# A change to a kernel

A Trainium2 kernel in raw Bass. Each change is traced through the code before it is run; then its result is given, and at the end why.

## The inputs

From the reference program:

~~~python
D_MODEL = 1024
BATCH = 1
SEQ = 4096
DEPTH = 1
DEC_BATCH = 1
DEC_SEQ = 64
PAST_LEN = 4096
CHUNK = 64
RET_HEADS = 4
RET_DK = D_MODEL // 8
RET_DV = D_MODEL // 8
RET_WIDTH = RET_HEADS * RET_DV
ATT_HEAD_DIM = 64
ATT_Q_HEADS = (D_MODEL // 2) // ATT_HEAD_DIM
ATT_KV_HEADS = 2
ATT_GROUP = ATT_Q_HEADS // ATT_KV_HEADS
ATT_WIDTH = ATT_Q_HEADS * ATT_HEAD_DIM
WINDOW = 128
MIX_WIDTH = RET_WIDTH + ATT_WIDTH
IN_WIDTH = (2 * RET_HEADS * RET_DK + RET_HEADS * RET_DV + RET_WIDTH
            + ATT_WIDTH + 2 * ATT_KV_HEADS * ATT_HEAD_DIM + ATT_WIDTH)
ROPE_BASE = 10000.0
NORM_EPS = 1e-6
GN_EPS = 1e-5
kernel_name = "hymba_retention_swa_sink_stream_step"
_drawn_inputs = setup_inputs
def setup_inputs(seed: int = 0) -> dict:
    key = jax.random.key(seed)
    ks = jax.random.split(key, 16)
    f = jnp.float32
    D = D_MODEL
    x_prompt = jax.random.normal(ks[0], (BATCH, SEQ, D), f)
    x_sample = jax.random.normal(ks[1], (DEC_BATCH, DEC_SEQ, D), f)
    c_prompt = jax.random.normal(ks[2], (BATCH, D), f)
    c_sample = jax.random.normal(ks[3], (DEC_BATCH, D), f)
    state_ret = 0.5 * jax.random.normal(ks[4], (DEPTH, DEC_BATCH, RET_HEADS, RET_DK, RET_DV), f)
    cache_k = jax.random.normal(ks[5], (DEPTH, DEC_BATCH, WINDOW, ATT_KV_HEADS, ATT_HEAD_DIM), f)
    cache_v = jax.random.normal(ks[6], (DEPTH, DEC_BATCH, WINDOW, ATT_KV_HEADS, ATT_HEAD_DIM), f)
    norm_g = 1.0 + 0.02 * jax.random.normal(ks[7], (DEPTH, D), f)
    w_ada = 0.5 * jax.random.normal(ks[8], (DEPTH, D, 3 * D), f) * D ** -0.5
    b_ada = 0.01 * jax.random.normal(ks[9], (DEPTH, 3 * D), f)
    w_in = jax.random.normal(ks[10], (DEPTH, D, IN_WIDTH), f) * D ** -0.5
    sink = 0.5 * jax.random.normal(ks[11], (DEPTH, ATT_Q_HEADS), f)
    w_out = jax.random.normal(ks[12], (DEPTH, MIX_WIDTH, D), f) * MIX_WIDTH ** -0.5
    final_g = 1.0 + 0.02 * jax.random.normal(ks[13], (D,), f)
    return {"x_prompt": x_prompt, "x_sample": x_sample, "c_prompt": c_prompt, "c_sample": c_sample,
            "state_ret": state_ret, "cache_k": cache_k, "cache_v": cache_v,
            "norm_g": norm_g, "w_ada": w_ada, "b_ada": b_ada, "w_in": w_in, "sink": sink,
            "w_out": w_out, "final_g": final_g}
def setup_inputs(seed=0):
    import zlib
    import numpy as np
    out = dict(_drawn_inputs(seed))
    spreads = {}
    factors = {'sink': 38.765, 'final_g': 7.524}
    for name, (base, spread) in spreads.items():
        noise = np.random.default_rng([zlib.crc32(name.encode()), seed]).standard_normal(out[name].shape)
        drawn = base * np.exp(spread * noise) if base else spread * noise
        out[name] = __import__('jax').numpy.asarray(drawn.astype(out[name].dtype))
    for name, factor in factors.items():
        out[name] = (out[name] * factor).astype(out[name].dtype)
    return out
~~~

## The kernel

This version passes the check below. Parts that the changes do not touch are left out, as marked.

~~~python
from contextlib import ExitStack
import concourse.bass as bass
from concourse import mybir
F32 = mybir.dt.float32
F32R = mybir.dt.float32r
ALU = mybir.AluOpType
ACT = mybir.ActivationFunctionType
P = 128
D = 1024
KC = D // P
SEQ = 4096
NT = SEQ // P
SAMPLE = NT
HALF = P // 2
COLS = 512
RH = 4
DK = 128
HD = 64
QH = 8
IN_W = 3328
OFF_RQ, OFF_RK, OFF_RV, OFF_RG, OFF_AQ, OFF_KV, OFF_AG = 0, 512, 1024, 1536, 2048, 2560, 2816
KV = 256
NORM_EPS = 1e-6
GN_EPS = 1e-5
GAMMA = [1.0 - 2.0 ** (-5 - h) for h in range(RH)]
SCORE_SCALE = HD ** -0.5
MASKED = -1e30
def build_program(nc, x_prompt, x_sample, c_prompt, c_sample, state_ret, cache_k, cache_v, norm_g, w_ada,
# ... lines 29 to 33 left out
    with ctx:
        def sb(name, shape, dt=F32, where=ctx):
            return where.enter_context(nc.sbuf_tensor(name, shape, dt))
        def sem(name):
            return ctx.enter_context(nc.semaphore(name))
# ... lines 39 to 43 left out
        xt0 = sb("xt0", [P, D])
        ident = sb("ident", [P, P])
        small = sb("small", [P, 40])
        neg_half = small[:, 0:8]
# ... lines 48 to 107 left out
        aq_flat = aq_row[:, :, :, :].rearrange("p h e d -> p (h e d)")
        kv_rows = [sb(f"kv_row{u}", [P, 3 * P]) for u in range(2)]
        v_prev = sb("v_prev", [P, P])
        aq_t = sb("aq_t", [P, QH, P], F32R)
# ... lines 112 to 115 left out
        mask = sb("mask", [P, 2, 2 * P])
        kv_cache = sb("kv_cache", [P, 3 * P])
        tiny_b = sb("tiny_b", [P, 64])
        neg_sink = tiny_b[:, 0:8]
# ... lines 120 to 129 left out
        bank = [ctx.enter_context(nc.psum_tensor(f"bank{i}", [P, COLS], F32)) for i in range(8)]
        za0, za1, xb0, xb1, qs_b, ky_b, out_b, upd_b = bank
        swap = xb1
        x_banks = (xb0, xb1), (out_b, upd_b)
        zb0, zb1, zb2, s0_b, s1_b, t0_b, t1_b, pv_b = bank
        c_loaded, mod_loaded, tab_loaded, state_loaded = (sem(n) for n in ("c_loaded", "mod_loaded", "tab_loaded", "state_loaded"))
        stage_loaded = [sem(f"stage{n}_loaded") for n in range(4)]
# ... lines 137 to 153 left out
        state_out, wide_set, h_first = sem("state_out"), sem("wide_set"), sem("h_first")
        fixed_loaded, hb_loaded, yr_loaded, cache_loaded, newer_loaded, kv_out = (
            sem(n) for n in ("fixed_loaded", "hb_loaded", "yr_loaded", "cache_loaded", "newer_loaded", "kv_out"))
        xb_loaded = [sem(f"xb{u}_loaded") for u in range(2)]
        y_stored = [sem(f"y{u}_stored") for u in range(2)]
        b_set, b_split, bh_hi, zb_ready = (sem(n) for n in ("b_set", "b_split", "bh_hi", "zb_ready"))
        kv_done, aq_hi, aq_lo, qk_transposed, aqt_done, ak_hi, ak_lo, k_shifted, v_shifted = (
            sem(n) for n in ("kv_done", "aq_hi", "aq_lo", "qk_transposed", "aqt_done", "ak_hi", "ak_lo", "k_shifted",
                             "v_shifted"))
        sb_ready, s_masked, bias_done, sarg_done, exp_done, p_transposed, pt0_done, pt1_done, pv_ready = (
            sem(n) for n in ("sb_ready", "s_masked", "bias_done", "sarg_done", "exp_done", "p_transposed", "pt0_done",
                             "pt1_done", "pv_ready"))
        ag_tanh, ag_done, den_done, rden_done, gate_scaled, gate_turned, ya_done, ya_hi, ya_lo = (
# ... lines 167 to 178 left out
        def wait(eng, s, value):
            if not (isinstance(value, int) and value <= 0):
                eng.wait_ge(s, value)
        def phase_a_over(eng):
            eng.wait_ge(yr_done, SAMPLE + 1)
            eng.wait_ge(yr_stored, 16 * (SAMPLE + 1))
            eng.wait_ge(state_out, 32)
        def heads(ap, n=RH):
            return ap.rearrange("p (h d) -> p h d", h=n)
# ... lines 188 to 192 left out
        pieces += [("w", w_in_k[:, 4 * s:4 * s + 4, off:off + COLS], g, 4 * s)
                   for g, off in enumerate((OFF_RQ, OFF_RK, OFF_RV, OFF_RG)) for s in range(2)]
        pieces += [("gate", w_ada_k[:, 2 * s:2 * s + 2, 2 * D:3 * D]) for s in range(4)]
        N_EARLY = len(pieces)
# ... lines 197 to 203 left out
        for n in range(len(pieces)):
            s = n % 4 if n < N_EARLY else n % 2
            slot_of.append(s)
            turns[s] += len(pieces[n][1]) if isinstance(pieces[n][1], list) else 1
            turn_of.append(turns[s])
        split_pieces = [n for n, p in enumerate(pieces) if p[0] in ("w", "kv")]
        split_no = {n: i for i, n in enumerate(split_pieces)}
        ada_no = {n: i for i, n in enumerate(n for n, p in enumerate(pieces) if p[0] in ("ada", "gate"))}
        def stage_view(n):
            ap = stages[slot_of[n]]
            if pieces[n][0] == "ada":
                return ap
            width = {"w": COLS, "gate": D, "kv": KV}[pieces[n][0]]
            return ap.rearrange("p (k n) -> p k n", n=width)
        def wait_piece_used(eng, n):
            if n in split_no:
                eng.wait_ge(w_lo_done, split_no[n] + 1)
            else:
                eng.wait_ge(ada_used, ada_no[n] + 1)
        def load_piece(eng, n):
            before = [m for m in range(n) if slot_of[m] == slot_of[n]]
            if before:
                wait_piece_used(eng, before[-1])
            if isinstance(pieces[n][1], list):
                for g, src in enumerate(pieces[n][1]):
                    eng.dma_start(stage_view(n)[g * HD:(g + 1) * HD], src).then_inc(stage_loaded[slot_of[n]], 16)
            else:
                eng.dma_start(stage_view(n), pieces[n][1]).then_inc(stage_loaded[slot_of[n]], 16)
        def arrived(eng, n):
            eng.wait_ge(stage_loaded[slot_of[n]], 16 * turn_of[n])
        def part_of(n, low):
            if pieces[n][0] == "kv":
                return (wkvl if low else wkvh)[:, :, :]
            g, k = pieces[n][2:]
            return (wl if low else wh)[:, g, k:k + 4, :]
        def free_of_phase_a(eng, n):
            if n > N_EARLY:
                eng.wait_ge(za_ready, 4 * SAMPLE + pieces[n][2] + 1)
        def split_hi(act, n):
            arrived(act, n)
            free_of_phase_a(act, n)
            nc.scalar.activation(part_of(n, False), stage_view(n), ACT.Copy).then_inc(w_hi_done, 1)
        def split_lo(dve, n):
            dve.wait_ge(w_hi_done, split_no[n] + 1)
            nc.vector.tensor_tensor(part_of(n, True), stage_view(n), part_of(n, False).bitcast(F32),
                                    ALU.subtract).then_inc(w_lo_done, 1)
        FIRST_W, FIRST_GATE = KC, KC + 8
        B_KV, B_Q, B_GATE, B_OUT, B_OUT_LATE = N_EARLY, N_EARLY + 1, N_EARLY + 3, N_EARLY + 5, N_EARLY + 7
        def phase_tiles(eng, slot, last):
            slot(0, 0)
            slot(0, 1)
            with eng.Fori(1, NT // 2 - 1) as i:
                slot(i, 0)
                slot(i, 1)
            for t in range(NT - 2, last + 1):
                slot(t // 2, t % 2)
        def key_rows(rows, e):
            return rows[:, 0:2 * P].rearrange("p (g e d) -> p g e d", g=2, e=2)[:, :, e, :]
        def cached(rows, half, newer):
            at = slice(HALF * half, HALF * (half + 1))
            of = slice(HALF * newer, HALF * (newer + 1))
            keys = cache_k[of, :].rearrange("p (g d) -> p g d", g=2)
            return [(key_rows(rows, e)[at], keys) for e in range(2)] + [(rows[at, 2 * P:3 * P], cache_v[of, :])]
        def by_pairs(ap):
            return ap.rearrange("p (g j d) -> p j g d", g=2, j=4)
        def static(i):
            return isinstance(i, int)
        def pe_turns(i, t):
            return static(i) and t in (0, SAMPLE)
        @block.sync
        def _(sp):
            for c, src in enumerate((c_prompt, c_sample)):
                sp.dma_start(c_in[:, c, :], src.rearrange("b (p k) -> (b p) k", k=KC)).then_inc(c_loaded, 16)
            sp.dma_start(ident[:, :], ident_tab).then_inc(c_loaded, 16)
            sp.dma_start(xt0[:, :], x_prompt[0:P, :]).then_inc(x_loaded, 16)
            for n in range(4):
# ... lines 280 to 293 left out
            for n in range(FIRST_W + 4, FIRST_GATE):
                load_piece(sp, n)
            def load_blocks(dst, src, loaded):
                for j in range(4):
                    sp.dma_start(dst[32 * j:32 * (j + 1), :].rearrange("r (k i c) -> r k i c", i=4, c=32),
                                 src.rearrange("(i r) (k j c) -> r k i j c", r=32, j=4, c=32)[:, :, :, j, :]
                                 ).then_inc(loaded, 16)
            def slot(i, u):
# ... lines 302 to 319 left out
                if not static(i) or 1 <= t < SAMPLE:
                    wait(sp, xn_stored, 16 * t)
                    load_blocks(xp, xn_dram[t + 1], xp_loaded)
                if not pe_turns(i, t) and (not static(i) or t < SAMPLE):
                    wait(sp, q_done, t + 1)
                    sp.dma_start(q_dram[t], q_row[:, :]).then_inc(q_stored, 16)
# ... lines 326 to 377 left out
            def slot_b(i, u):
                t = 2 * i + u
                front = not static(i) or t <= SAMPLE
                if not static(i) or t >= 2:
                    wait(sp, fin_done, t - 1)
                    if static(i) and t - 2 == SAMPLE:
                        sp.dma_start(y_sample, xts[u][HALF:P, :]).then_inc(y_stored[u], 16)
                    else:
                        sp.dma_start(y_prompt[bass.ts(t - 2, P), :], xts[u][:, :]).then_inc(y_stored[u], 16)
                if static(i) and t == SAMPLE + 1:
                    sp.wait_ge(o1_read, NT)
                    sp.dma_start(out_gate[:, :], gate_dram[1:2, :].partition_broadcast(P)).then_inc(fixed_loaded, 16)
                if front:
                    if not (static(i) and t == 0):
                        wait(sp, yr_turned, t)
                        load_blocks(yr_in, yr_dram[t], yr_loaded)
                    wait(sp, y_stored[u], 16 * i)
                    if static(i) and t == SAMPLE:
                        wait(sp, pv_ready, 2 * (t - 1))
                        wait(sp, v_shifted, t - 1)
                        for dst, src in cached(kv_rows[u], 0, 1):
                            sp.dma_start(dst, src).then_inc(newer_loaded, 16)
                        sp.wait_ge(b_set, 3)
                        sp.dma_start(xts[u][HALF:P, :], x_sample).then_inc(xb_loaded[u], 16)
                    else:
                        sp.dma_start(xts[u][:, :], x_prompt[bass.ts(t, P), :]).then_inc(xb_loaded[u], 16)
                if not static(i) or 1 <= t < SAMPLE:
                    wait(sp, b_split, t + 1)
                    sp.dma_start(hf[:, :, :].rearrange("p k r -> p (k r)"), h_dram[t + 1]).then_inc(hb_loaded, 16)
                if front and not pe_turns(i, t):
                    wait(sp, aq_lo, t + 1)
                    sp.dma_start(aq_dram[t], aq_flat.bitcast(F32)).then_inc(aq_stored, 16)
                    wait(sp, aq_stored, 16 * t)
                    load_blocks(aq_flat.bitcast(F32), aq_dram[t], aq_loaded)
                if static(i) and t == 0:
                    for half in range(2):
                        for dst, src in cached(kv_cache, half, 0):
                            sp.dma_start(dst, src).then_inc(cache_loaded, 16)
                if static(i) and t in (NT - 1, SAMPLE):
                    sp.wait_ge(kv_done, t + 1)
                    if t == SAMPLE:
                        sp.wait_ge(newer_loaded, 3 * 16)
                    k_new, v_new = (k_prompt, v_prompt) if t == NT - 1 else (k_sample, v_sample)
                    sp.dma_start(k_new.rearrange("p (g d) -> p g d", g=2), key_rows(kv_rows[u], 0)).then_inc(kv_out, 16)
                    sp.dma_start(v_new, kv_rows[u][:, 2 * P:3 * P]).then_inc(kv_out, 16)
            phase_tiles(sp, slot_b, SAMPLE + 2)
            sp.wait_ge(kv_out, 64)
# ... lines 425 to 428 left out
        def _(pool):
# ... lines 430 to 435 left out
            def prep(i, u):
                t = 2 * i + u
                wait(pool, ssq_done, t + 1)
                nc.gpsimd.tensor_tensor(meansq, ssq[:, 0:1], norm_eps, ALU.add).then_inc(rstd_mean, 1)
                wait(pool, rstd_mean, t + 1)
                wait(pool, xn_done, t)
                nc.gpsimd.tensor_tensor(rstd, meansq, neg_half[:, 0:1], ALU.pow).then_inc(rstd_done, 1)
# ... lines 443 to 463 left out
            def slot_b(i, u):
                t = 2 * i + u
                front = not static(i) or t <= SAMPLE
                back = not static(i) or 1 <= t <= SAMPLE + 1
                if front and (not static(i) or 1 <= t < SAMPLE):
                    wait(pool, sb_ready, 2 * t)
                    wait(pool, ak_hi, t)
                    wait(pool, ak_lo, t)
                    for ak in (ak_h, ak_l):
                        last = nc.gpsimd.tensor_tensor(ak[:, :, 0:P], ak[:, :, P:2 * P].bitcast(F32),
                                                       zero.unsqueeze(1).to_broadcast([P, 2, P]), ALU.add)
                    last.then_inc(k_shifted, 1)
                if front and (not static(i) or t >= 1):
                    wait(pool, pv_ready, 2 * t)
                    if static(i) and t == SAMPLE:
                        pool.wait_ge(cache_loaded, 6 * 16)
                        nc.gpsimd.tensor_copy(v_prev[:, :], kv_cache[:, 2 * P:3 * P]).then_inc(v_shifted, 1)
                    else:
                        nc.gpsimd.tensor_tensor(v_prev[:, :], kv_rows[1 - u][:, 2 * P:3 * P], zero.to_broadcast([P, P]),
                                                ALU.add).then_inc(v_shifted, 1)
                if static(i) and t == SAMPLE:
                    pool.wait_ge(y_stored[0], 16 * (NT // 2))
                    nc.gpsimd.memset(xt0[0:HALF, :], 0.0).then_inc(b_set, 1)
                if back:
                    wait(pool, fsq_done, t)
                    wait(pool, fin_done, t - 1)
                    nc.gpsimd.tensor_tensor(meansq, ssq[:, 0:1], ssq[:, 1:2], ALU.add).then_inc(fsum_done, 1)
                    wait(pool, fsum_done, t)
                    nc.gpsimd.tensor_tensor(meansq, meansq, norm_eps, ALU.add).then_inc(fmean_done, 1)
                    wait(pool, fmean_done, t)
                    nc.gpsimd.tensor_tensor(rstd, meansq, neg_half[:, 0:1], ALU.pow).then_inc(frstd_done, 1)
            phase_tiles(pool, slot_b, SAMPLE + 2)
        @block.scalar
        def _(act):
            act.wait_ge(c_loaded, 48)
            nc.scalar.activation(c_th, c_in, ACT.Tanh, scale=0.5).then_inc(c_tanh, 1)
            def square(i, u):
                t = 2 * i + u
                wait(act, x_loaded, 16 * (t + 1))
                if static(i) and 1 <= t <= 2:
                    act.wait_ge(x_transposed, t)
                wait(act, rstd_mean, t)
                nc.scalar.activation(xn[:, :], xt0[:, :], ACT.Square, scale=D ** -0.5, accum_out=ssq[:, 0:1]).then_inc(ssq_done, 1)
            def modulate(i, u, sample=False, chunks=range(KC)):
# ... lines 508 to 517 left out
                for k in chunks:
                    if static(i) and t <= 1:
                        b, at = x_banks[t][k // 4], (k % 4) * P
                    else:
                        b, at = xn, k * P
                    src = b[:, at + lo:at + P]
                    last = nc.scalar.activation(hf[:, k, lo:P], src, ACT.Identity, bias=h_shift[:, k, c:c + 1],
                                                scale=h_scale[:, k, c:c + 1])
                last.then_inc(h_done, 1)
            def split_hb(i, u):
                t = 2 * i + u
                wait(act, hb_loaded, 16 * (t + 1))
                if static(i) and t == 0:
                    act.wait_ge(za_ready, 4 * (SAMPLE + 1))
                wait(act, zb_ready, 3 * t)
                nc.scalar.activation(hh0[:, :, :], hf[:, :, :], ACT.Copy).then_inc(bh_hi, 1)
            def slot(i, u):
                t = 2 * i + u
                front = not static(i) or t <= SAMPLE
                back = not static(i) or t >= 1
                nxt = (i + (u + 1) // 2, (u + 1) % 2)
                if not static(i) or t + 1 <= SAMPLE:
# ... lines 540 to 572 left out
            def softmax(i, u, half):
                t = 2 * i + u
                n = 2 * t + half + 1
                wait(act, bias_done, n)
                for j in range(4):
                    h = 4 * half + j
                    nc.scalar.activation(s_row[:, j, :], s_row[:, j, :], ACT.Exp, bias=s_bias[:, h:h + 1],
                                         scale=SCORE_SCALE, accum_out=row_sum[:, h:h + 1])
                wait(act, sarg_done, n)
                nc.scalar.activation(sink_exp[:, 4 * half:4 * half + 4], sink_arg[:, 4 * half:4 * half + 4],
                                     ACT.Exp).then_inc(exp_done, 1)
            def p_out(i, u, half):
                t = 2 * i + u
                wait(act, p_transposed, 2 * t + half + 1)
                wait(act, pv_ready, 2 * t + half)
                nc.scalar.activation(p_t[:, 0].rearrange("p b r -> p (b r)"), t0_b[:, :], ACT.Copy).then_inc(pt0_done, 1)
            def slot_b(i, u):
                t = 2 * i + u
                front = not static(i) or t <= SAMPLE
                back = not static(i) or 1 <= t <= SAMPLE + 1
                prev = (i + (u - 1) // 2, (u + 1) % 2)
                if front:
# ... lines 595 to 598 left out
                    keys = zb0[lo:P, 0:P].rearrange("p (g d) -> p g d", g=2).unsqueeze(2).to_broadcast([P - lo, 2, 2, HD])
                    nc.scalar.activation(kv_rows[u][lo:P, 0:2 * P].rearrange("p (g e d) -> p g e d", g=2, e=2), keys, ACT.Copy)
                    nc.scalar.activation(kv_rows[u][lo:P, 2 * P:3 * P], zb0[lo:P, P:2 * P], ACT.Copy).then_inc(kv_done, 1)
                if back:
                    softmax(*prev, 0)
                if front:
                    wait(act, zb_ready, 3 * t + 2)
                    wait(act, qk_transposed, t)
                    wait(act, aqt_done, t)
                    nc.scalar.activation(aq_row[:, :, 0, :].rearrange("p (j g) d -> p j g d", g=2), by_pairs(zb1[:, :]),
                                         ACT.Copy).then_inc(aq_hi, 1)
                if back:
                    p_out(*prev, 0)
                    softmax(*prev, 1)
# ... lines 613 to 619 left out
                if static(i) and t == 0:
                    split_hi(act, B_OUT_LATE)
                if back:
                    p_out(*prev, 1)
                    wait(act, gate_turned, t)
# ... lines 625 to 628 left out
                if front:
                    wait(act, qk_transposed, t + 1)
                    wait(act, sb_ready, 2 * t)
                    if static(i) and t == SAMPLE:
                        nc.scalar.activation(ak_h[:, :, 0:P], s1_b[:, 2 * P:4 * P].rearrange("p (g r) -> p g r", g=2), ACT.Copy)
                    else:
                        wait(act, k_shifted, t)
                    nc.scalar.activation(ak_h[:, :, P:2 * P], s1_b[:, 0:2 * P].rearrange("p (g r) -> p g r", g=2),
                                         ACT.Copy).then_inc(ak_hi, 1)
                    if pe_turns(i, t):
                        for b, src in enumerate((t0_b, t1_b)):
                            last = nc.scalar.activation(aq_t[:, 4 * b:4 * b + 4, :].rearrange("p k r -> p (k r)"), src[:, :],
                                                        ACT.Copy)
                        last.then_inc(aqt_done, 1)
# ... lines 643 to 645 left out
                if static(i) and t == 0:
                    split_hi(act, B_OUT_LATE + 1)
                if back:
                    xr = xts[1 - u]
                    wait(act, x0_added, t)
# ... lines 651 to 658 left out
        def _(dve):
            V = nc.vector
# ... lines 661 to 668 left out
            def normalise(i, u):
                t = 2 * i + u
                wait(dve, rstd_done, t + 1)
                V.tensor_scalar(xn[:, :], xt0[:, :], rstd, None, ALU.mult).then_inc(xn_done, 1)
            def turn_x(i, u):
                t = 2 * i + u
                wait(dve, xp_loaded, 4 * 16 * (t - 1))
                V.transpose(xn[:, :], xp[:, :]).then_inc(x_turned, 1)
            def split_h(i, u):
                t = 2 * i + u
                wait(dve, h_done, t + 1)
                wait(dve, za_ready, 4 * (t - 1))
                V.tensor_copy(hhs[u][:, :, :], hf[:, :, :]).then_inc(hi_done, 1)
                wait(dve, hi_done, t + 1)
                V.tensor_tensor(hls[u][:, :, :], hf[:, :, :], hhs[u][:, :, :].bitcast(F32), ALU.subtract).then_inc(lo_done, 1)
            def split_hb(i, u):
                t = 2 * i + u
                wait(dve, bh_hi, t + 1)
                V.tensor_tensor(hl0[:, :, :], hf[:, :, :], hh0[:, :, :].bitcast(F32), ALU.subtract).then_inc(b_split, 1)
            def rotate(t, z, row, zread, mul, done):
                z4 = z[:, :].rearrange("p (h e d) -> p h e d", h=RH, e=2)
                sin = rope[:, 64:192].rearrange("p (e d) -> p e d", e=2).unsqueeze(1).to_broadcast([P, RH, 2, 64])
                cos = rope[:, 0:64].unsqueeze(1).to_broadcast([P, 2 * RH, 64])
                V.tensor_tensor(swap[:, :].rearrange("p (h e d) -> p h e d", h=RH, e=2), z4[:, :, ::-1, :], sin,
                                ALU.mult).then_inc(mul, 1)
                V.tensor_tensor(heads(row[:, :], 8), heads(z[:, :], 8), cos, ALU.mult).then_inc(zread, 1)
                wait(dve, mul, t + 1)
                wait(dve, zread, t + 1)
                V.tensor_tensor(row[:, :], row[:, :], swap[:, :], ALU.add).then_inc(done, 1)
            def slot(i, u):
                t = 2 * i + u
                front = not static(i) or t <= SAMPLE
                back = not static(i) or t >= 1
                nxt = (i + (u + 1) // 2, (u + 1) % 2)
                more = not static(i) or t + 1 <= SAMPLE
# ... lines 704 to 716 left out
                if static(i) and t == 0:
                    for n in range(FIRST_W + 4, FIRST_W + 6):
                        split_lo(dve, n)
                if back:
                    wait(dve, out_ready, t)
                    wait(dve, gn_mv_done, t - 1)
# ... lines 723 to 736 left out
                if more and not (static(i) and t == 0):
                    turn_x(*nxt)
                if back:
                    wait(dve, gn_rstd_done, t)
                    wait(dve, yr_stored, 16 * (t - 1))
# ... lines 742 to 749 left out
                if front:
# ... lines 751 to 756 left out
                    wait(dve, out_ready, t)
                    if pe_turns(i, t):
                        wait(dve, q_turned, t + 1)
                        V.tensor_tensor(q_t[:, :], qs_b[:, :], qdec[:, :], ALU.mult).then_inc(qt_done, 1)
# ... lines 761 to 825 left out
            def mask_max(i, u, half):
# ... lines 827 to 833 left out
                for j in range(4):
                    h = 4 * half + j
                    src = (s0_b, s1_b)[j // 2][:, (j % 2) * 2 * P:(j % 2 + 1) * 2 * P]
                    last = V.tensor_tensor_reduce(out=s_row[:, j, :], in0=src, in1=m, scale=1.0, scalar=MASKED,
                                                  op0=ALU.add, op1=ALU.max, accum_out=s_max[:, h:h + 1])
                last.then_inc(s_masked, 1)
                hs = slice(4 * half, 4 * half + 4)
                wait(dve, s_masked, n)
                wait(dve, exp_done, n - 2)
                V.scalar_tensor_tensor(s_bias[:, hs], s_max[:, hs], -SCORE_SCALE, neg_sink[:, hs], ALU.mult,
# ... lines 844 to 846 left out
            def p_out(i, u, half):
                t = 2 * i + u
                wait(dve, p_transposed, 2 * t + half + 1)
                wait(dve, pv_ready, 2 * t + half)
                V.tensor_copy(p_t[:, 1].rearrange("p b r -> p (b r)"), t1_b[:, :]).then_inc(pt1_done, 1)
            def split_yr(i, u):
                t = 2 * i + u
                wait(dve, yr_loaded, 4 * 16 * (t + 1))
                wait(dve, yr_split, t)
                V.transpose(yr_f[:, :, :].rearrange("p k r -> p (k r)"),
                            yr_in[:, :]).then_inc(yr_turned, 1)
                wait(dve, yr_turned, t + 1)
                wait(dve, yr_used, t)
                V.tensor_copy(yh[:, 0:4, :], yr_f[:, :, :]).then_inc(yr_hi, 1)
                wait(dve, yr_hi, t + 1)
                V.tensor_tensor(yl[:, 0:4, :], yr_f[:, :, :], yh[:, 0:4, :].bitcast(F32), ALU.subtract).then_inc(yr_split, 1)
            def final(i, u):
                t = 2 * i + u
                wait(dve, frstd_done, t + 1)
                V.scalar_tensor_tensor(xts[u][:, :], xts[u][:, :], rstd, fin_g[:, :], ALU.mult, ALU.mult).then_inc(fin_done, 1)
            def slot_b(i, u):
                t = 2 * i + u
                front = not static(i) or t <= SAMPLE
                back = not static(i) or 1 <= t <= SAMPLE + 1
                prev = (i + (u - 1) // 2, (u + 1) % 2)
                nxt = (i + (u + 1) // 2, (u + 1) % 2)
                if static(i) and t == 1:
                    dve.wait_ge(fixed_loaded, 80)
                    V.tensor_scalar(neg_sink, neg_sink, -1.0, None, ALU.mult).then_inc(const_set, 1)
                    dve.wait_ge(const_set, 3)
                if back:
                    mask_max(*prev, 0)
                if static(i) and t == 1:
                    split_yr(0, 0)
                if not static(i) or t >= 2:
                    final(i - 1, u)
                if back:
                    p_out(*prev, 0)
                    mask_max(*prev, 1)
                if front:
# ... lines 887 to 894 left out
                    last.then_inc(ag_done, 1)
                if back:
                    wait(dve, exp_done, 2 * t)
                    wait(dve, gate_scaled, t - 1)
# ... lines 899 to 907 left out
                if not static(i) or t + 1 <= SAMPLE:
                    split_hb(*nxt)
                if back:
                    wait(dve, pv_ready, 2 * t)
                    wait(dve, ya_hi, t - 1)
# ... lines 913 to 919 left out
                if front:
                    if not pe_turns(i, t):
                        wait(dve, aq_loaded, 4 * 16 * t)
                        wait(dve, ya_lo, t)
# ... lines 924 to 927 left out
                    if static(i) and t == SAMPLE:
                        V.tensor_tensor(ak_l[:, :, 0:P], s1_b[:, 2 * P:4 * P].rearrange("p (g r) -> p g r", g=2),
                                        ak_h[:, :, 0:P].bitcast(F32), ALU.subtract)
                    V.tensor_tensor(ak_l[:, :, P:2 * P], s1_b[:, 0:2 * P].rearrange("p (g r) -> p g r", g=2),
                                    ak_h[:, :, P:2 * P].bitcast(F32), ALU.subtract).then_inc(ak_lo, 1)
                if static(i) and t == 0:
                    for n in range(B_OUT_LATE, len(pieces)):
                        split_lo(dve, n)
                if front and not (static(i) and t == 0):
                    split_yr(i, u)
                if back:
                    if static(i) and t == SAMPLE + 1:
                        dve.wait_ge(fixed_loaded, 96)
# ... lines 941 to 944 left out
                    wait(dve, x0_added, t - 1)
                    V.tensor_tensor(o_part[:, :], zb0[:, :], out_gate[:, 0:COLS], ALU.mult).then_inc(o0_read, 1)
                    wait(dve, xb_loaded[1 - u], 16 * (i + u))
                    wait(dve, o0_read, t)
                    V.tensor_tensor(xr[:, 0:COLS], xr[:, 0:COLS], o_part[:, :], ALU.add).then_inc(x0_added, 1)
                    wait(dve, o1_ready, t)
                    wait(dve, x1_added, t - 1)
                    V.tensor_tensor(o_part1[:, :], zb1[:, :], out_gate[:, COLS:D], ALU.mult).then_inc(o1_read, 1)
                    wait(dve, o1_read, t)
                    V.tensor_tensor(xr[:, COLS:D], xr[:, COLS:D], o_part1[:, :], ALU.add).then_inc(x1_added, 1)
            phase_tiles(dve, slot_b, SAMPLE + 2)
        @block.tensor
        def _(pe):
            mm = nc.tensor.matmul
            def dense(out, xh, xl, weights, part=(0, 1, 2), chunks=range(KC), first=True, last=True):
                w_hi, w_lo = weights
                passes = [(xh, w_hi), (xh, w_lo), (xl, w_hi)]
                for n in part:
                    a, b = passes[n]
                    for k in chunks:
                        ins = mm(out, a[:, k, :], b[:, k, :], start=first and n == part[0] and k == chunks[0],
                                 stop=last and n == part[-1] and k == chunks[-1])
                return ins
            def group(g):
                return wh[:, g], wl[:, g]
            def transpose_x(t):
                pe.wait_ge(xn_done, t + 1)
                for k in range(KC):
                    last = nc.tensor.transpose(x_banks[t][k // 4][:, (k % 4) * P:(k % 4 + 1) * P],
                                               xn[:, k * P:(k + 1) * P], ident[:, :])
                last.then_inc(x_transposed, 1)
            pe.wait_ge(c_ready, 2)
            pe.wait_ge(c_loaded, 48)
            transpose_x(0)
            for k in range(KC):
                arrived(pe, k)
                for j in range(4):
                    last = mm(out_b[32 * j:32 * j + 32, :], c_wide[:, k, :], stages[slot_of[k]][:, j * COLS:(j + 1) * COLS],
                              start=k == 0, stop=k == KC - 1, tile_position=(0, 32 * j))
                last.then_inc(ada_used, 1)
            pe.wait_ge(mod_rows_out, 1)
            for b in range(4):
                last = nc.tensor.transpose(upd_b[:, b * P:(b + 1) * P], mod_rows[:, b * P:(b + 1) * P], ident[:, :])
            last.then_inc(mod_transposed, 1)
            def dense_first(out, g):
                pe.wait_ge(w_hi_done, 2 * g + 2)
                if g == 0:
                    pe.wait_ge(hi_done, 1)
                dense(out, hh0, hl0, group(g), part=(0,), last=False)
                pe.wait_ge(lo_done, 1)
                dense(out, hh0, hl0, group(g), part=(2,), first=False, last=False)
                pe.wait_ge(w_lo_done, 2 * g + 2)
                return dense(out, hh0, hl0, group(g), part=(1,), first=False)
            def dense_kv(i, u):
                t = 2 * i + u
                wait(pe, b_split, t + 1)
                wait(pe, o0_read, t - 1)
                if static(i) and t == 0:
                    pe.wait_ge(w_lo_done, split_no[B_KV] + 1)
                    pe.wait_ge(v_done, SAMPLE + 1)
                dense(zb0[:, 0:KV], hh0, hl0, (wkvh, wkvl)).then_inc(zb_ready, 1)
            def slot(i, u):
                t = 2 * i + u
                front = not static(i) or t <= SAMPLE
                back = not static(i) or t >= 1
                first = static(i) and t == 0
                h_hi, h_lo = hhs[u], hls[u]
                if front:
                    if first:
                        dense_first(za0[:, :], 0).then_inc(za_ready, 1)
                    else:
                        wait(pe, lo_done, t + 1)
                        wait(pe, v_done, t)
                        dense(za0[:, :], h_hi, h_lo, group(0)).then_inc(za_ready, 1)
                if back:
                    wait(pe, st_done, t)
                    wait(pe, state_done, t - 1)
                    wait(pe, gn_done, t - 1)
                    wait(pe, v_done, t)
                    st = state_s if static(i) and t - 1 == SAMPLE else state
                    for h in range(RH):
                        c = slice(h * DK, (h + 1) * DK)
                        mm(out_b[:, c], s_t[:, c], v_row[:, c], start=True, stop=False)
                        last = mm(out_b[:, c], q_t[:, c], st[:, c], start=False, stop=True)
                    last.then_inc(out_ready, 1)
                    for h in range(RH):
                        c = slice(h * DK, (h + 1) * DK)
                        last = mm(upd_b[:, c], k_row[:, c], v_dec[:, c], start=True, stop=True)
                    last.then_inc(upd_ready, 1)
                if static(i) and t == SAMPLE + 1:
                    dense_kv(0, 0)
                    pe.wait_ge(w_lo_done, split_no[B_GATE - 1] + 1)
                    pe.wait_ge(rg_done, SAMPLE + 1)
                    dense(zb1[:, :], hh0, hl0, group(0)).then_inc(zb_ready, 1)
                    pe.wait_ge(w_lo_done, split_no[B_OUT - 1] + 1)
                    dense(zb2[:, :], hh0, hl0, group(1)).then_inc(zb_ready, 1)
                if first:
                    transpose_x(1)
                if front:
                    wait(pe, rg_done, t)
                    if first:
                        dense_first(za1[:, :], 1).then_inc(za_ready, 1)
                    else:
                        dense(za1[:, :], h_hi, h_lo, group(1)).then_inc(za_ready, 1)
                    if pe_turns(i, t):
                        wait(pe, q_done, t + 1)
                        wait(pe, st_done, t)
                        for h in range(RH):
                            c = slice(h * DK, (h + 1) * DK)
                            last = nc.tensor.transpose(qs_b[:, c], q_row[:, c], ident[:, :])
                        last.then_inc(q_turned, 1)
                    wait(pe, zq_read, t + 1)
                    if first:
                        dense_first(za0[:, :], 2).then_inc(za_ready, 1)
                    else:
                        dense(za0[:, :], h_hi, h_lo, group(2)).then_inc(za_ready, 1)
                if front:
                    wait(pe, zk_read, t + 1)
                    early, late = ((0, 2), (1,)) if first else ((0, 1), (2,))
                    if first:
                        pe.wait_ge(w_hi_done, 8)
                    dense(za1[:, :], h_hi, h_lo, group(3), part=early, last=False)
                    wait(pe, k_done, t + 1)
                    wait(pe, kt_done, t)
                    for h in range(RH):
                        c = slice(h * DK, (h + 1) * DK)
                        last = nc.tensor.transpose(ky_b[:, c], k_row[:, c], ident[:, :])
                    last.then_inc(k_transposed, 1)
                    if first:
                        pe.wait_ge(w_lo_done, 8)
                    dense(za1[:, :], h_hi, h_lo, group(3), part=late, first=False).then_inc(za_ready, 1)
                    wait(pe, st_done, t)
                    wait(pe, qt_done, t + 1)
                    wait(pe, kt_done, t + 1)
                    for h in range(RH):
                        c = slice(h * DK, (h + 1) * DK)
                        last = mm(qs_b[:, c], k_t[:, c], q_t[:, c], start=True, stop=True)
                    last.then_inc(s_ready, 1)
                if static(i) and t == 1:
                    for s in range(4):
                        n = FIRST_GATE + s
                        arrived(pe, n)
                        for kk in range(2):
                            for j in range(2):
                                last = mm(xb0[32 * j:32 * j + 2, :], c_silu[:, 2 * s + kk, :],
                                          stage_view(n)[:, kk, j * COLS:(j + 1) * COLS], start=s == 0 and kk == 0,
                                          stop=s == 3 and kk == 1, tile_position=(0, 32 * j))
                        last.then_inc(ada_used, 1)
            phase_tiles(pe, slot, SAMPLE + 1)
            def scores(i, u, half):
                t = 2 * i + u
                if half == 0:
                    if static(i) and t == 0:
                        pe.wait_ge(b_set, 2)
                    wait(pe, aqt_done, t + 1)
                    wait(pe, ak_hi, t + 1)
                    wait(pe, ak_lo, t + 1)
                    wait(pe, gate_out, t)
                wait(pe, s_masked, 2 * t + half)
                for j in range(4):
                    dst = (s0_b, s1_b)[j // 2][:, (j % 2) * 2 * P:(j % 2 + 1) * 2 * P]
                    q = aq_t[:, 4 * half + j, :]
                    mm(dst, q, ak_h[:, j % 2, :], start=True, stop=False)
                    last = mm(dst, q, ak_l[:, j % 2, :], start=False, stop=True)
                last.then_inc(sb_ready, 1)
            def turn_p(i, u, half):
                t = 2 * i + u
                wait(pe, exp_done, 2 * t + half + 1)
                wait(pe, pt0_done, 2 * t + half)
                wait(pe, pt1_done, 2 * t + half)
                for j in range(4):
                    at = 2 * (j % 2) + j // 2
                    for s in range(2):
                        last = nc.tensor.transpose((t0_b, t1_b)[s][:, at * P:(at + 1) * P],
                                                   s_row[:, j, s * P:(s + 1) * P], ident[:, :])
                last.then_inc(p_transposed, 1)
            def weigh(i, u, half):
                t = 2 * i + u
                wait(pe, pt0_done, 2 * t + half + 1)
                wait(pe, pt1_done, 2 * t + half + 1)
                if half == 0:
                    wait(pe, v_shifted, t)
                    wait(pe, ya_done, t)
                for s in range(2):
                    for g in range(2):
                        cols = slice(g * HD, (g + 1) * HD)
                        v = v_prev[:, cols] if s == 0 else kv_rows[u][:, 2 * P + g * HD:2 * P + (g + 1) * HD]
                        last = mm(pv_b[cols, half * 2 * P:(half + 1) * 2 * P], v, p_t[:, s, 2 * g:2 * g + 2, :],
                                  start=s == 0, stop=s == 1, tile_position=(0, g * HD))
                last.then_inc(pv_ready, 1)
            def slot_b(i, u):
                t = 2 * i + u
                front = not static(i) or t <= SAMPLE
                back = not static(i) or t >= 1
                prev = (i + (u - 1) // 2, (u + 1) % 2)
                def retention_out_0():
                    wait(pe, yr_split, t)
                    wait(pe, kv_done, t + 1 if front else t)
                    if static(i) and t == 1:
                        pe.wait_ge(w_lo_done, len(split_pieces))
                    dense(zb0[:, :], yh, yl, group(2), chunks=range(4), last=False)
                def retention_out_1(part=(0, 1, 2)):
                    wait(pe, aq_lo, t + 1 if front else t)
                    ins = dense(zb1[:, :], yh, yl, group(3), part=part, chunks=range(4), first=part[0] == 0, last=False)
                    if part[-1] == 2:
                        ins.then_inc(yr_used, 1)
                first = static(i) and t == 0
                if front and not first:
                    dense_kv(i, u)
                if back:
                    scores(*prev, 0)
                    if not front:
                        wait(pe, o0_read, t - 1)
                        retention_out_0()
                if front and not first:
                    wait(pe, o1_read, t - 1)
                    dense(zb1[:, :], hh0, hl0, group(0)).then_inc(zb_ready, 1)
                if back:
                    turn_p(*prev, 0)
                    scores(*prev, 1)
                    if not front:
                        wait(pe, o1_read, t - 1)
                        retention_out_1()
                if front and not first:
                    wait(pe, ag_done, t)
                    wait(pe, fsq_done, t - 1)
                    dense(zb2[:, :], hh0, hl0, group(1), part=(0,), last=False)
                if back:
                    weigh(*prev, 0)
                if front and not first:
                    dense(zb2[:, :], hh0, hl0, group(1), part=(1, 2), first=False).then_inc(zb_ready, 1)
                if back:
                    turn_p(*prev, 1)
                    if front:
                        retention_out_0()
                    wait(pe, gate_scaled, t)
                    wait(pe, s_masked, 2 * t)
                    for b in range(4):
                        last = nc.tensor.transpose(s0_b[:, b * P:(b + 1) * P], a_gates[1 - u][:, b * P:(b + 1) * P], ident[:, :])
                    last.then_inc(gate_turned, 1)
                    weigh(*prev, 1)
                    if front:
                        retention_out_1(part=(0, 1))
                if front:
                    wait(pe, kv_done, t + 1)
                    if pe_turns(i, t):
                        wait(pe, aq_hi, t + 1)
                        wait(pe, aq_lo, t + 1)
                        wait(pe, pt0_done, 2 * t)
                        wait(pe, pt1_done, 2 * t)
                        for h in range(QH):
                            nc.tensor.transpose((t0_b, t1_b)[h // 4][:, (h % 4) * P:(h % 4 + 1) * P],
                                                aq_row[:, h, :, :].rearrange("p e d -> p (e d)").bitcast(F32), ident[:, :])
                    sources = [kv_rows[u]]
                    if static(i) and t == SAMPLE:
                        pe.wait_ge(cache_loaded, 6 * 16)
                        pe.wait_ge(newer_loaded, 3 * 16)
                        sources.append(kv_cache)
                    wait(pe, s_masked, 2 * t)
                    wait(pe, ak_lo, t)
                    for s, src in enumerate(sources):
                        for g in range(2):
                            last = nc.tensor.transpose(s1_b[:, (2 * s + g) * P:(2 * s + g + 1) * P],
                                                       src[:, g * P:(g + 1) * P], ident[:, :])
                    last.then_inc(qk_transposed, 1)
                if back:
                    if front:
                        retention_out_1(part=(2,))
                    wait(pe, ya_lo, t)
                    dense(zb0[:, :], yh, yl, group(2), chunks=range(4, 8), first=False).then_inc(o0_ready, 1)
                    dense(zb1[:, :], yh, yl, group(3), chunks=range(4, 8), first=False).then_inc(o1_ready, 1)
            phase_tiles(pe, slot_b, SAMPLE + 1)
def tables():
    import numpy as np
    f = np.float32
    inv = f(1) / np.power(10000.0, (np.arange(0, DK, 2, dtype=f) / f(DK)).astype(np.float64)).astype(f)
    row = np.arange((NT + 1) * P).astype(f)
    row[SAMPLE * P + HALF:] = SEQ + np.arange(HALF)
    ang = (row[:, None] * inv[None, :]).astype(np.float64)
    cos, sin = np.cos(ang), np.sin(ang)
    rope = np.concatenate([cos, -sin, sin], axis=1).astype(f).reshape(NT + 1, P, 192)
    p = np.arange(P)
    g = np.array(GAMMA)
    causal = (p[:, None] <= p[None, :]).astype(np.float64)
    decay = np.concatenate([causal * g[h] ** -(p[:, None] + 1.0) * DK ** -0.5 for h in range(RH)], axis=1).astype(f)
    qdec = np.concatenate([g[h] ** (p + 1.0) for h in range(RH)]).astype(f)[None, :]
    vdec = np.stack([g[h] ** (P - 1.0 - p) * DK ** -0.5 for h in range(RH)], axis=1).astype(f)
    key = np.arange(2 * P)[None, :]
    seen = np.where(p[:, None] < HALF, key < P + HALF, key >= HALF)
    mask = np.stack([np.where(seen, 0.0, MASKED), np.where(seen & (key >= P), 0.0, MASKED)], axis=1).astype(f)
    return {"rope_tab": rope, "ident_tab": np.eye(P, dtype=f), "decay_tab": decay, "qdec_tab": qdec, "vdec_tab": vdec,
            "mask_tab": mask}
_OUTS = [("y_prompt", (SEQ, D), (1, SEQ, D)), ("y_sample", (HALF, D), (1, HALF, D)),
         ("ret_prompt", (RH, DK, DK), (1, 1, RH, DK, DK)), ("k_prompt", (P, P), (1, 1, P, 2, HD)),
         ("v_prompt", (P, P), (1, 1, P, 2, HD)), ("ret_sample", (RH, DK, DK), (1, 1, RH, DK, DK)),
         ("k_sample", (P, P), (1, 1, P, 2, HD)), ("v_sample", (P, P), (1, 1, P, 2, HD))]
_SHAPES = {"x_prompt": (SEQ, D), "x_sample": (HALF, D), "c_prompt": (1, D), "c_sample": (1, D),
           "state_ret": (RH, DK, DK), "cache_k": (P, P), "cache_v": (P, P), "norm_g": (1, D), "w_ada": (D, 3 * D),
           "b_ada": (1, 3 * D), "w_in": (D, IN_W), "sink": (1, QH), "w_out": (D, D), "final_g": (1, D)}
def kernel(**inputs):
    import numpy as np
    import concourse.bacc as bacc
    from concourse.bass_utils import run_bass_kernel_spmd
    nc = bacc.Bacc("TRN2", target_bir_lowering=False, num_devices=1, dynamic_dma_scratch_size=1024)
    arrays, args = {}, []
    given = {n: np.ascontiguousarray(inputs[n]).reshape(s) for n, s in _SHAPES.items()}
    given.update(tables())
    for name, a in given.items():
        arrays["in_" + name] = a
        args.append(nc.dram_tensor("in_" + name, a.shape, F32, kind="ExternalInput").ap())
    for i, (name, shape, _) in enumerate(_OUTS):
        args.append(nc.dram_tensor(f"out_{i}", shape, F32, kind="ExternalOutput").ap())
    args.append(nc.dram_tensor("xn_scratch", (NT + 1, P, D), F32, kind="Internal").ap())
    args.append(nc.dram_tensor("q_scratch", (NT + 1, P, COLS), F32, kind="Internal").ap())
    args.append(nc.dram_tensor("aq_scratch", (NT + 1, P, 2 * COLS), F32, kind="Internal").ap())
    args.append(nc.dram_tensor("h_scratch", (NT + 1, P, D), F32, kind="Internal").ap())
    args.append(nc.dram_tensor("yr_scratch", (NT + 1, P, COLS), F32, kind="Internal").ap())
    args.append(nc.dram_tensor("gate_scratch", (2, D), F32, kind="Internal").ap())
    build_program(nc, *args)
    r = run_bass_kernel_spmd(nc, [arrays], core_ids=[0])
    return tuple(r.results[0][f"out_{i}"].reshape(full) for i, (_, _, full) in enumerate(_OUTS))
~~~

## The check

Each version is built for the chip and then run in the instruction-level simulator with its race detector on. The run must end, and the outputs must be finite and agree with the reference within bounds. A version can fail by a data race, a semaphore race, a deadlock, NaN or inf, wrong values, a read of memory that it has not written, or a refusal by the build. The simulator fills memory that was never written with NaN and refuses most reads of bytes that still belong to an earlier tile. The race detector takes semaphore waits and drains, with what follows from them, as order. Queue order serves between TensorE's matmuls and transposes, except in the row-tile case below; on another engine it does not order a compute instruction's write after an earlier compute instruction's read, whatever the distance. It also counts as data races, when nothing orders them, two engines on one PSUM bank and 32-partition quadrant, reads included; two matmuls from different row tiles of one tiling mode into one bank and quadrant; and two Pool instructions in which different Q7 cores both read or both write the same 16 partitions, the cores being counted from each operand's start partition. A wait on an engine's compute instruction covers its earlier compute instructions. Most reads of SBUF or PSUM bytes last written under another tensor's name are refused, padding included.

## Change 1, to the kernel above

~~~diff
--- before.py
+++ after.py
@@ -1132,6 +1132,21 @@
                         last = mm(pv_b[cols, half * 2 * P:(half + 1) * 2 * P], v, p_t[:, s, 2 * g:2 * g + 2, :],
                                   start=s == 0, stop=s == 1, tile_position=(0, g * HD))
                 last.then_inc(pv_ready, 1)
+            def turn_keys(i, u):
+                t = 2 * i + u
+                wait(pe, kv_done, t + 1)
+                sources = [kv_rows[u]]
+                if static(i) and t == SAMPLE:
+                    pe.wait_ge(cache_loaded, 6 * 16)
+                    pe.wait_ge(newer_loaded, 3 * 16)
+                    sources.append(kv_cache)
+                wait(pe, s_masked, 2 * t)
+                wait(pe, ak_lo, t)
+                for s, src in enumerate(sources):
+                    for g in range(2):
+                        last = nc.tensor.transpose(s1_b[:, (2 * s + g) * P:(2 * s + g + 1) * P],
+                                                   src[:, g * P:(g + 1) * P], ident[:, :])
+                last.then_inc(qk_transposed, 1)
             def slot_b(i, u):
                 t = 2 * i + u
                 front = not static(i) or t <= SAMPLE
@@ -1177,14 +1192,17 @@
                     turn_p(*prev, 1)
                     if front:
                         retention_out_0()
+                        retention_out_1(part=(0,))
                     wait(pe, gate_scaled, t)
                     wait(pe, s_masked, 2 * t)
                     for b in range(4):
                         last = nc.tensor.transpose(s0_b[:, b * P:(b + 1) * P], a_gates[1 - u][:, b * P:(b + 1) * P], ident[:, :])
                     last.then_inc(gate_turned, 1)
+                    if front and not pe_turns(i, t):
+                        turn_keys(i, u)
                     weigh(*prev, 1)
                     if front:
-                        retention_out_1(part=(0, 1))
+                        retention_out_1(part=(1,))
                 if front:
                     wait(pe, kv_done, t + 1)
                     if pe_turns(i, t):
@@ -1195,18 +1213,8 @@
                         for h in range(QH):
                             nc.tensor.transpose((t0_b, t1_b)[h // 4][:, (h % 4) * P:(h % 4 + 1) * P],
                                                 aq_row[:, h, :, :].rearrange("p e d -> p (e d)").bitcast(F32), ident[:, :])
-                    sources = [kv_rows[u]]
-                    if static(i) and t == SAMPLE:
-                        pe.wait_ge(cache_loaded, 6 * 16)
-                        pe.wait_ge(newer_loaded, 3 * 16)
-                        sources.append(kv_cache)
-                    wait(pe, s_masked, 2 * t)
-                    wait(pe, ak_lo, t)
-                    for s, src in enumerate(sources):
-                        for g in range(2):
-                            last = nc.tensor.transpose(s1_b[:, (2 * s + g) * P:(2 * s + g + 1) * P],
-                                                       src[:, g * P:(g + 1) * P], ident[:, :])
-                    last.then_inc(qk_transposed, 1)
+                    if pe_turns(i, t):
+                        turn_keys(i, u)
                 if back:
                     if front:
                         retention_out_1(part=(2,))
~~~

### Trace

1. The diff, hunk by hunk.
 - Hunk 1 adds `turn_keys(i, u)`. It waits on `kv_done`, at `SAMPLE` also on `cache_loaded` and `newer_loaded`, then on `s_masked` and `ak_lo`. It transposes `kv_rows[u]` (and `kv_cache` at `SAMPLE`) into `s1_b` (bank4) and increments `qk_transposed`.
 - Hunk 2a adds `retention_out_1(part=(0,))` after `retention_out_0()`. It touches `zb1` (bank1), `yh`, group 3 of the weights and a wait on `aq_lo`.
 - Hunk 2b calls `turn_keys` after `gate_turned` and before `weigh(*prev, 1)` when `front and not pe_turns(i, t)`.
 - Hunk 2c shrinks the later `retention_out_1(part=(0, 1))` to `part=(1,)`.
 - Hunk 3 replaces the inline key transposes in the `front` block by `turn_keys`, called only when `pe_turns(i, t)`.

2. Is each tile's key transpose issued exactly once? `pe_turns` is true only for static t = 0 and t = 32.
 - t=0: `back` is False, so the new site is skipped and the `front` site runs. `qk_transposed` becomes 1.
 - t=1: `back` and `front` hold and `pe_turns` is False, so the new site runs and the old one is skipped. The count is 2.
 - Inside the `Fori`, t=2..29: `static(i)` is False, so `pe_turns` is False and the new site runs once per tile. After t=16 the count is 17.
 - t=30 and 31 are static and take the new site. At t=32 the old site runs, giving 33. At t=33 `front` is False and neither runs.
 The consumers ask for `t + 1`, or for `t` one slot later, and the counts agree.

3. Which waits belonged to the removed block? They were `cache_loaded`, `newer_loaded`, `s_masked` 2t and `ak_lo` t, and all four lines stand in `turn_keys`. The `kv_done` wait remains at the old place and is repeated in the function. The `aq_row` transposes for t=0 and t=32 still precede `turn_keys`, so `qk_transposed` t+1 still covers them for ACT's copies out of `t0_b` and `t1_b`. `wait(act, qk_transposed, t)` before `aq_hi` likewise still covers t=0's reads of `aq_row` when t=1.

4. Can the earlier write of `s1_b` hit a reader? At slot t the bank was last written by `scores(*prev, 1)`. Its DVE reader is `mask_max(prev, 1)`, with n = 2(t-1)+1+1 = 2t, ending in `last.then_inc(s_masked, 1)`. At t=16 the wait is for 32, which is both halves of tiles 0 to 15. The older readers are ACT's `ak_h` and DVE's `ak_l` copies of tile t-1: `scores(*prev, 0)` already waited for `ak_hi` t and `ak_lo` t in this slot, and `turn_keys` repeats the second. No other printed access to bank4 falls there. The `s0_b` gate transposes go to bank3, and ACT or DVE activity on bank3 is no conflict with bank4.

5. Does `turn_keys` read `kv_rows[u]` too early? ACT's last key/value copy carries `.then_inc(kv_done, 1)`, and `kv_done` ≥ t+1 covers both copies, since a wait on an engine's compute instruction covers its earlier compute instructions. `retention_out_0` already took the same wait earlier in the slot. The bytes are written under the name `kv_row{u}` for the full 128 rows when t is between 1 and 31, as far as the printed slices with `lo` show. The line setting `lo` is left out, but the old site read the same rows.

6. `qk_transposed` now fires before `weigh(*prev, 1)` and before part 1 of the output. Did a consumer lean on it to cover that weigh?
 - Writes of `p_t` wait on `pv_ready` explicitly, in both `p_out` functions.
 - Pool's `v_prev` write waits on `pv_ready` 2t.
 - ACT's `ak_h` write of columns P:2P needs `sb_ready` 2t (the last `scores` of the previous tile) and `k_shifted` t. Neither concerns the weigh.
 - DVE's `ak_l` write needs `scores(*prev, 1)` over; DVE passed `s_masked` 2t, which follows the matmuls it read. Its wait for ACT's half lies in left-out lines and is not altered.
 - `kv_rows[1 - u]`, read by `weigh(*prev, 1)`, is rewritten in slot t+1 from `zb0`. The matmuls that make those values are `dense_kv` of slot t+1, issued after the weigh on the tensor queue. The exact ACT wait is in left-out lines, but the copy needs that product. PE matmuls start and complete in program order, as the Trainium skill's "TensorE: Matmul & The Clock Gate" states.
 Nothing printed used the old position as a fence for the weigh.

7. Is `zb1` free when part 0 starts it? In this slot `zb1` held the attention queries. ACT reads it for `aq_hi`, DVE for `aq_lo`. `retention_out_1` opens with `wait(pe, aq_lo, t + 1 if front else t)`; at t=16 that is 17, and the low half subtracts the finished high half, so ACT's read is over too. The DVE line that increments `aq_lo` is left out. The old code rested on the same wait for its part 0.

8. Does the accumulation survive the split? `dense` sets `start=first and n == part[0] and k == chunks[0]`. Part (0,) gives `first=True`, so only its chunk 0 starts the bank. Part (1,) gives `first = part[0]==0`, which is False, so it adds. Part (2,) adds and increments `yr_used`; then chunks 4..7 add with `first=False`. Between parts 0 and 1 PE writes banks 3, 4 and 7 only, so no `start` clears the written bits of bank1; the PSUM page of the Trainium skill limits that clearing to the output's own bank and quadrants. The set of products is unchanged: hi·hi, hi·lo, lo·hi.

9. Are `yh` and the weights ready for part 0? `retention_out_0` runs directly before and waits `yr_split` t, and at t=1 also `w_lo_done` for all pieces. DVE overwrites `yh[:, 0:4]` only after `yr_used`, still raised by part 2. That closes the operand side.

10. Can the earlier `aq_lo` wait deadlock? It now precedes the gate transposes and `weigh(*prev, 1)`. A cycle would need DVE to reach `aq_lo` only after something PE issues later: `gate_turned` t or `pv_ready` 2t. ACT's `aq_hi` needs `zb_ready` 3t+2, `qk_transposed` t and `aqt_done` t, all from earlier PE work or the previous slot. On DVE the increment lies in left-out lines of `slot_b`. The printed frame places a `front` block ending in `last.then_inc(ag_done, 1)` before the `back` block that waits `exp_done` 2t and before `wait(dve, pv_ready, 2 * t)`. SP needs `aq_lo` t+1 to feed `aq_loaded`, which DVE awaits further on, so `aq_lo` precedes that point. Whether it lies before the `pv_ready` wait is not printed; nothing printed makes it depend on the gate or the weigh.

11. Can `turn_keys` itself stall? By that point `kv_done` t+1, `s_masked` 2t and `ak_lo` t have all been passed by PE in the same slot. They add no new dependence, and the earlier signal only frees ACT sooner, behind its own `gate_turned` wait.

12. Operands: the transposes keep the same fp32 sources, identity and 128-column outputs within a bank. No storage grows.

13. Forecast: no certain fault emerges. The riskiest new access is part 0's overwrite of `zb1`, closed by `wait(pe, aq_lo, t + 1 if front else t)`. The remaining doubt is a deadlock if the unseen `aq_lo` increment sits behind `pv_ready` on DVE. The `s1_b` write is closed by `wait(pe, s_masked, 2 * t)` and `wait(pe, ak_lo, t)`. The version is expected to pass.

Verdict before the run: it passes the check (chance of passing: 88 in 100).

### Result

The version passed the check. It also gave the right result on a Trainium2 chip.

## Why change 1 passed

A near version failed with a data race:

~~~text
PsumBankConflict: PSUM bank conflict (core 0): Activation READ(bank5) and the earlier PE WRITE(bank5) both use PSUM bank 5, partitions 0-31, and nothing orders them: the earlier instruction is PE instruction #9276 and engine Activation is only synchronized with PE instructions through #9268.
Prior Instruction I-5015 :  PE Matmult out=[dt.float32@bank5_set+384:[[512, 128], [1, 128]]] in=[dt.float32@ident_set:[[128, 128], [1, 128]], dt.float32@aq_row_set+384:[[1024, 128], [1, 128]]] start_tensor_calc=True stop_tensor_calc=True is_transpose=True tile_size=(128, 128) tile_position=(0, 0) 
[cut]
~~~

From that version to this one:

~~~diff
--- before.py
+++ after.py
@@ -1199,5 +1199,5 @@
                         last = nc.tensor.transpose(s0_b[:, b * P:(b + 1) * P], a_gates[1 - u][:, b * P:(b + 1) * P], ident[:, :])
                     last.then_inc(gate_turned, 1)
-                    if front:
+                    if front and not pe_turns(i, t):
                         turn_keys(i, u)
                     weigh(*prev, 1)
@@ -1214,5 +1214,5 @@
                             nc.tensor.transpose((t0_b, t1_b)[h // 4][:, (h % 4) * P:(h % 4 + 1) * P],
                                                 aq_row[:, h, :, :].rearrange("p e d -> p (e d)").bitcast(F32), ident[:, :])
-                    if not back:
+                    if pe_turns(i, t):
                         turn_keys(i, u)
                 if back:
~~~

The tightest place is the last tile, t = `SAMPLE` = 32, where `pe_turns(i, t)` and `back` both hold. There PE also transposes `aq_row` into `t0_b` and `t1_b`. ACT copies those banks into `aq_t` after `wait(act, qk_transposed, t + 1)`, with no other printed wait on PE for them. That wait covers the `aq_row` transposes only if PE issues them before the increment in `turn_keys`. `if front and not pe_turns(i, t):` and `if pe_turns(i, t):` keep this so: at t = 0 and 32 `turn_keys` stands behind those eight transposes.

The near version used `if front:` and `if not back:`. At t = 32 `back` is True, so `turn_keys` ran at the earlier site and raised `qk_transposed` to 33 before the `aq_row` transposes. ACT could then read while PE still wrote. The message fits: bank5 is `t0_b`, and the earlier write is a transpose of `aq_row_set+384` into `bank5_set+384`, head 3. It names ACT's read only as a read of bank5; likely it is the `aq_t` copy. At t = 0 both versions use the later site.

The deciding rule, from the check and the Trainium skill's PSUM page, is that two engines may not touch one bank and quadrant unordered. Which transposes the wait covers follows from the code's issue order.

The trace in hindsight. Step 3 decided it: "The aq_row transposes for t=0 and t=32 still precede turn_keys" is the order the near version broke. Step 2 settled which site runs for each t, with a final count of 33. Step 13 ranked the `zb1` overwrite and the `s1_b` write as the risks, but the near fault lay on bank5 and only step 3 had closed it. Steps 5, 6, 7 and 10 rested partly on left-out lines: `lo`, an ACT wait, the `aq_lo` increment. The result settles step 10's doubt about a deadlock behind `pv_ready`: the run ended, in the simulator and on the chip.

To carry over. When a block that raises a semaphore is moved earlier, list every earlier instruction on that engine whose completion a waiter takes from that increment, and check each loop case, above all the last tile, for work that now comes after it.
